# A change to a kernel

A Trainium2 kernel in raw Bass. Each change is traced through the code before it is run; then its result is given, and at the end why.

## The inputs

From the reference program:

~~~python
D_MODEL = 1024
BATCH = 1
SEQ = 1024
DEPTH = 2
POOL_WIDTH = 512
POOL_WINDOWS = (2, 4, 8, 16)
POOL_GROUP = POOL_WIDTH // len(POOL_WINDOWS)
CONV_WIDTH = 512
CONV_K = 3
AB_IN = 2 * POOL_WIDTH + 4 * CONV_WIDTH
AB_MIX = POOL_WIDTH + CONV_WIDTH
MLA_HEADS = 16
QK_NOPE = 64
QK_ROPE = 32
V_HEAD = 64
Q_LORA = 768
KV_LORA = 256
QK_HEAD = QK_NOPE + QK_ROPE
MLA_WIDTH = MLA_HEADS * V_HEAD
C_IN = Q_LORA + KV_LORA + QK_ROPE + MLA_WIDTH
ROPE_THETA = 10000.0
Q_BLOCK = 128
EPS = 1e-6
N_EVEN = (DEPTH + 1) // 2
N_ODD = DEPTH // 2
kernel_name = "hybrid_pool_shortconv_mla_trunk"
_drawn_inputs = setup_inputs
def setup_inputs(seed: int = 0) -> dict:
    key = jax.random.key(seed)
    ks = jax.random.split(key, 17)
    nrm = jax.random.normal
    f32 = jnp.float32
    x = nrm(ks[0], (BATCH, SEQ, D_MODEL), f32)
    offset = jax.random.randint(ks[1], (BATCH, 1), 0, 1024, dtype=jnp.int32)
    positions = (offset + jnp.arange(SEQ, dtype=jnp.int32)[None, :]).astype(jnp.int32)
    return {
        "x": x,
        "positions": positions,
        "norm_ab": 1.0 + 0.02 * nrm(ks[2], (N_EVEN, D_MODEL), f32),
        "w_in_ab": nrm(ks[3], (N_EVEN, D_MODEL, AB_IN), f32) * D_MODEL ** -0.5,
        "pool_w": nrm(ks[4], (N_EVEN, len(POOL_WINDOWS), POOL_GROUP, POOL_GROUP), f32) * POOL_GROUP ** -0.5,
        "pool_scale": 1.0 + 0.1 * nrm(ks[5], (N_EVEN, POOL_WIDTH), f32),
        "conv_w": nrm(ks[6], (N_EVEN, CONV_K, CONV_WIDTH), f32) * CONV_K ** -0.5,
        "w_out_ab": nrm(ks[7], (N_EVEN, AB_MIX, D_MODEL), f32) * AB_MIX ** -0.5,
        "norm_c": 1.0 + 0.02 * nrm(ks[8], (N_ODD, D_MODEL), f32),
        "w_in_c": nrm(ks[9], (N_ODD, D_MODEL, C_IN), f32) * D_MODEL ** -0.5,
        "q_lat_norm": 1.0 + 0.02 * nrm(ks[10], (N_ODD, Q_LORA), f32),
        "w_uq": nrm(ks[11], (N_ODD, Q_LORA, MLA_HEADS * QK_HEAD), f32) * Q_LORA ** -0.5,
        "kv_lat_norm": 1.0 + 0.02 * nrm(ks[12], (N_ODD, KV_LORA), f32),
        "w_ukv": nrm(ks[13], (N_ODD, KV_LORA, MLA_HEADS * (QK_NOPE + V_HEAD)), f32) * KV_LORA ** -0.5,
        "q_head_norm": 1.0 + 0.02 * nrm(ks[14], (N_ODD, QK_HEAD), f32),
        "k_head_norm": 1.0 + 0.02 * nrm(ks[15], (N_ODD, QK_HEAD), f32),
        "w_out_c": nrm(ks[16], (N_ODD, MLA_WIDTH, D_MODEL), f32) * MLA_WIDTH ** -0.5,
    }
def setup_inputs(seed=0):
    import zlib
    import numpy as np
    out = dict(_drawn_inputs(seed))
    spreads = {}
    factors = {'norm_ab': 3.122,
     'norm_c': 8.0,
     'q_lat_norm': 8.0,
     'kv_lat_norm': 8.0,
     'q_head_norm': 8.0,
     'k_head_norm': 8.0}
    for name, (base, spread) in spreads.items():
        noise = np.random.default_rng([zlib.crc32(name.encode()), seed]).standard_normal(out[name].shape)
        drawn = base * np.exp(spread * noise) if base else spread * noise
        out[name] = __import__('jax').numpy.asarray(drawn.astype(out[name].dtype))
    for name, factor in factors.items():
        out[name] = (out[name] * factor).astype(out[name].dtype)
    return out
~~~

## The kernel

This version passes the check below. Parts that the changes do not touch are left out, as marked.

~~~python
from contextlib import ExitStack
import concourse.bass as bass
import numpy as np
from concourse import mybir
F32 = mybir.dt.float32
F32R = mybir.dt.float32r
I32 = mybir.dt.int32
F16 = mybir.dt.float16
BF16 = mybir.dt.bfloat16
ACT = mybir.ActivationFunctionType
ALU = mybir.AluOpType
AX_X, AX_XY = mybir.AxisListType.X, mybir.AxisListType.XY
P = 128
BANK = 512
S = 1024
D = 1024
NT = S // P
# ... lines 18 to 23 left out
HEADS, NOPE, ROPE, VH = 16, 64, 32, 64
QKH = NOPE + ROPE
HALF = ROPE // 2
Q_LORA, KV_LORA = 768, 256
KQ, KKV = Q_LORA // P, KV_LORA // P
# ... lines 29 to 44 left out
KVG, QG = HPG * (NOPE + VH), HPG * QKH
GROUP_W = KKV * KVG + KQ * QG
def f32(ap):
    return ap.bitcast(F32)
def by_tile(dram):
    return dram.rearrange("(t p) c -> p t c", p=P)
class Chain:
    def __init__(self, eng, sem, base=0):
        self.eng, self.sem, self.base, self.n = eng, sem, base, 0
    def __call__(self, ins):
        self.n += 1
        ins.then_inc(self.sem, 1)
# ... lines 57 to 64 left out
def rsqrt(nc, link, y, t, x):
    rsqrt_guess(nc, link, y, x)
    for _ in range(3):
        rsqrt_newton(nc, link, y, t, x)
def three_passes(nc, out, w_hi, w_lo, a_hi, a_lo, first, last, resumed=False):
    nc.tensor.matmul(out, w_hi, a_hi, start=first, stop=False, skip_group_check=resumed)
    nc.tensor.matmul(out, w_hi, a_lo, start=False, stop=False, skip_group_check=resumed)
    return nc.tensor.matmul(out, w_lo, a_hi, start=False, stop=last, skip_group_check=resumed)
def phase(nc, name, ctx):
    def sb(n, shape, dt=F32):
        return ctx.enter_context(nc.sbuf_tensor(f"{name}_{n}", shape, dt))
    def ps(n, shape):
        return ctx.enter_context(nc.psum_tensor(f"{name}_{n}", shape, F32))
    def sem(n):
        return ctx.enter_context(nc.semaphore(f"{name}_{n}"))
    return sb, ps, sem
# ... lines 81 to 91 left out
class Joint:
    def __init__(self, nc, ctx, ring_at, w_place, lat_lo):
        def sem(name):
            return ctx.enter_context(nc.semaphore(f"joint_{name}"))
        def at(name, shape, dt, offset):
            return nc.alloc_sbuf_tensor_at(f"joint_{name}", shape, dt, offset=offset)
# ... lines 98 to 101 left out
        self.lat_hi = at("lat_hi", [P, KQ + KKV, S], F32R, w_place + GROUP_W * 4)
        self.lat_lo = lat_lo
        self.rstd_at = w_place + GROUP_W * 4 + (KQ + KKV) * S * 4
        half = KKV * KVG * 4
        kv_raw, uq_raw = at("kv_raw0", [P, KKV, KVG], F32, w_place), at("uq_raw0", [P, KQ, QG], F32, w_place + half)
        kv_lo, uq_lo = at("kv_lo0", [P, KKV, KVG], F32R, w_place), at("uq_lo0", [P, KQ, QG], F32R, w_place + half)
# ... lines 108 to 111 left out
        pairs = [at(f"uq_hi0_{n}", [P, 2, QG], F32R, ring_at + place * tile) for n, place in enumerate((2, 4, 5))]
        self.kv_hi0 = [kv_hi[:, k, :] for k in range(KKV)]
        self.uq_hi0 = [pairs[k // 2][:, k % 2, :] for k in range(KQ)]
def front(nc, x_t, gamma, w_in, pool_w, pool_scale, conv_w, w_out, x1_t, gamma1, w_lat, positions, q_lat_g, kv_lat_g,
          q_head_g, k_head_g, w_ukv, w_uq, ident, arena, ring_at, w_place, banks, joint, y, latent, gate, rms_qkv, q_tab,
          k_rope, k_rope_ss, gain, score_scale, rms_v, v_unscale, keep):
    sb, ps, sem = phase(nc, "front", keep)
# ... lines 119 to 127 left out
    def at(name, shape, dt, offset):
        return nc.alloc_sbuf_tensor_at(f"front_{name}", shape, dt, offset=offset)
# ... lines 130 to 133 left out
    ROW = S * 4
    x = at("x", [P, NK, S], F32, arena)
    e_rows = [arena + (8 + row) * ROW for row in (4, 6)]
    early_w = [at(f"early{n}", [P, NK, P], F32, e_rows[n]) for n in range(EARLY)]
    early_lo = [at(f"early_lo{n}", [P, NK, P], F32R, e_rows[n]) for n in range(EARLY)]
    early_hi = [at(f"early_hi{n}", [P, NK, P], F32R, e_rows[n] + ROW) for n in range(EARLY)]
    r_small = [at(f"r11_{c}", [P, 2, BANK], F16, arena + c * ROW) for c in range(CHUNKS)]
    r_wide = [at(f"r2_{c}", [P, 2, S], F16, arena + (CHUNKS + c) * ROW) for c in range(CHUNKS)]
    s_holes = [x[:, n, BANK:] for n in range(4)]
    t_form = at("t_form", [P, 3, 2, CHUNKS, BANK], F16, arena + 16 * ROW)
    set_b = at("set_b", [P, FORMS, 2, BANK], F16, arena + 24 * ROW)
    snap = at("snap", [P, 3, BANK], F32, arena + 24 * ROW + FORMS * 4 * BANK)
    raw_at = (arena + 22 * ROW, arena + 30 * ROW)
    a_four_hi, a_four_lo = [at(f"a4_{n}", [P, 4, BANK], F16, ring_at + (n * RING + 1) * NK * P * 4) for n in (1, 0)]
    a_three_hi, a_three_lo = [at(f"a3_{n}", [P, 3, BANK], F16, ring_at + (n * RING + 2) * NK * P * 4) for n in (1, 0)]
    act0_hi, act0_lo = at("act0_hi", [P, NK, S], F32R, arena + 16 * ROW), at("act0_lo", [P, NK, S], F32R, arena + 24 * ROW)
    y_hi, y_lo = at("y_hi", [P, NK, S], F32R, arena), at("y_lo", [P, NK, S], F32R, arena + 8 * ROW)
    gam_row = at("gam_row", [P, D], F32, w_place + 8 * ROW)
    t1 = at("t1", [P, BANK], F32, w_place + 10 * ROW + 6 * P * 4)
    t_raw = [[at(f"t{n}_{c}", [P, BANK], F32, w_place + row * ROW + c % 2 * (ROW // 2)) for c in range(CHUNKS)
              for row in (rows[c // 2],)] for n, rows in ((2, (0, 2)), (3, (3, 4)), (4, (8, 9)))]
    t1_hi, t1_lo = at("t1_hi", [P, CHUNKS, BANK], F16, w_place + ROW), at("t1_lo", [P, CHUNKS, BANK], F16, w_place + 5 * ROW)
    raw_later = [at(f"raw{n}", [P, 2, NK, P], F32, raw_at[n]) for n in range(2)]
    act1_hi, act1_lo = at("act1_hi", [P, NK, S], F32R, arena + 16 * ROW), at("act1_lo", [P, NK, S], F32R, arena + 24 * ROW)
# ... lines 158 to 164 stand in the diff
    pw_hi, pw_lo = at("pw_hi", [P, P], F32R, pw_at + 4 * P * 4), at("pw_lo", [P, P], F32R, pw_at + 5 * P * 4)
    x1 = [row("x1_0", 0), row("x1_1", 2), row("x1_2", 3)]
    x1_sq = [row("x1_sq0", 4), row("x1_sq1", 1)]
    sq = at("sq", [P, 2, S], F32, w_place + 4 * ROW)
    wide = at("wide", [P, KKV, KV_COLS], F32, w_place)
    squares, krt = row("squares", 8), row("krt", 9)
    TAB = NT * HALF * 4
    rest = w_place + GROUP_W * 4
    prod = at("prod", [P, 4, NT, HALF], F32, rest)
    kr = at("kr", [P, NT, ROPE], F32, rest + 4 * TAB)
    assert rest + 6 * TAB <= w_place + 4 * ROW
    ktab = at("ktab", [P, 4, NT, HALF], F32, w_place + 7 * ROW)
    trig = at("trig", [P, 2, NT, HALF], F32, w_place + 7 * ROW + 4 * TAB)
    red = at("red", [P, 2, NT, HALF], F32, w_place + 7 * ROW + 6 * TAB)
    ang, turns = at("ang", [P, NT, HALF], F32, pw_at), at("turns", [P, NT, HALF], F32, pw_at + TAB)
    kr2 = at("kr2", [P, NT, ROPE], F32, pw_at + 2 * TAB)
    scl, cw = sb("scl", [P, GROUPS]), sb("cw", [P, CONV_K, GROUPS])
    gam, gam1, gam_lat = sb("gam", [P, NK]), sb("gam1", [P, NK]), sb("gam_lat", [P, LAT])
    count, inv, head = [sb(name, [P, max(WINDOWS)]) for name in ("count", "inv", "head")]
    ones = sb("ones", [P, P])
    g_top, gs, unit = sb("g_top", [P, 1]), sb("gs", [P, NK]), sb("unit", [P, 1])
# ... lines 186 to 191 stand in the diff
    pos_i, pos, freq = sb("pos_i", [P, NT], I32), sb("pos", [P, NT]), sb("freq", [P, HALF])
    head_g, peak, over = sb("head_g", [P, 2, QKH]), sb("peak", [P, 2]), sb("over", [P, 2])
    w_peak, w_top = sb("w_peak", [P, KKV, VGROUPS]), sb("w_top", [P, VGROUPS])
    tops, top_diag, v_scale = sb("tops", [P, 1]), sb("top_diag", [P, VGROUPS]), sb("v_scale", [P, VGROUPS])
    proj = banks[:, 0:2 * RING].rearrange("p (r b) c -> p r (b c)", b=2)
    pooled = banks[:, 2 * RING:].rearrange("p b c -> p (b c)")
    small_ps = pooled[:, :BANK]
    turned_ps = pooled[:, BANK:BANK + NT * ROPE].rearrange("p (t r) -> p t r", t=NT)
    TOP_AT, SPREAD_AT = 2 * NT + P, 2 * NT + 2 * P
    w_loaded = [sem(f"w_loaded{n}") for n in range(RING)]
    early_loaded = [sem(f"early_loaded{n}") for n in range(EARLY)]
    gam_row_in, raw_in = sem("gam_row_in"), [sem(f"raw_in{n}") for n in range(2)]
    h_ready, t_added, act_high, act_low = sem("h_ready"), sem("t_added"), sem("act_high"), sem("act_low")
    row_peak, row_spread, scale_set, s_added = sem("row_peak"), sem("row_spread"), sem("scale_set"), sem("s_added")
    form_high, form_low, pair_ready = sem("form_high"), sem("form_low"), sem("pair_ready")
    snapped, c_done, c21_done, tapped, ch_ready = sem("snapped"), sem("c_done"), sem("c21_done"), sem("tapped"), sem("ch_ready")
    hi_done, lo_done, proj_ready = sem("hi_done"), sem("lo_done"), joint.proj_ready
    evacuated, lat_out = joint.evacuated, sem("lat_out")
    filled, shaped, counted = sem("filled"), sem("shaped"), sem("counted")
    gamma_in, small = sem("gamma_in"), sem("small")
    x_in = [sem(f"x_in{k}") for k in range(NK)]
    x_high, x_done, squared, added = sem("x_high"), sem("x_done"), sem("squared"), sem("added")
    summed, spread_ready, spread, rstd_set = sem("summed"), sem("spread_ready"), sem("spread"), sem("rstd_set")
# ... lines 215 to 229 left out
    SPLIT_ORDER = [0, 1, 2, 4, 5, 6, 3, 7]
    Z_PART, PAIR_PARTS = (1, 5), ((0, 2), (3, 4))
    FIRST_FORMS = 3 * CHUNKS
    s_first = [sums[:, n // 2, n % 2 * BANK:(n % 2 + 1) * BANK] for n in range(4)]
# ... lines 234 to 274 left out
    def form_split(p, i, part):
        if p % 2:
            return set_b[:, i, part]
        if i < 4:
            return (a_four_hi, a_four_lo)[part][:, i]
        return (a_three_hi, a_three_lo)[part][:, i - 4]
    def right(i, part, c):
        if i == 0:
            return r_small[c][:, part]
        if i == 1:
            return (t1_hi, t1_lo)[part][:, c]
        if i in (3, 5):
            return r_wide[c][:, part, halves[1 if i == 3 else 0]]
        return t_form[:, {2: 0, 4: 1, 6: 2}[i], part, c]
# ... lines 289 to 291 left out
    def spread_ps(p):
        return pooled[:, 0:1] if p == 0 else pair_bank(p, 5)[:, 0:1]
# ... lines 294 to 297 left out
    def product_with_rows(src):
        return src.unsqueeze(2).to_broadcast([P, NT, P])
    def sync(sp):
# ... lines 301 to 337 left out
        sp.dma_start(gam_row[:], gamma.unsqueeze(0).to_broadcast([P, D])).then_inc(gam_row_in, 16)
# ... lines 339 to 374 left out
    def gpsimd(pool):
        nc.gpsimd.memset(ones[:], 1.0).then_inc(filled, 1)
        pool.wait_ge(filled, 2)
        nc.gpsimd.affine_select(out=ident[:], in_=ident[:], compare_op=ALU.not_equal, fill=1.0,
# ... lines 379 to 384 left out
        for p in range(PAIRED):
# ... lines 386 to 394 left out
            nc.gpsimd.tensor_tensor(s2, s1, quarter[0][0], ALU.subtract).then_inc(s_added, 1)
            pool.wait_ge(s_added, 4 * p + 2)
            nc.gpsimd.tensor_tensor(s4, quarter[0][1], s2, ALU.subtract).then_inc(s_added, 1)
            nc.gpsimd.tensor_tensor(s3, quarter[0][0], quarter[1][0], ALU.subtract).then_inc(s_added, 1)
        for i, m in enumerate([1, 2, 3, 4, 5, 7]):
# ... lines 400 to 404 left out
    def scalar(act):
# ... lines 406 to 408 left out
        nc.scalar.activation(warm[:], ones[:, :NT], ACT.Copy)
# ... lines 410 to 419 left out
        def x_split(k, cols=slice(0, S)):
            act.wait_ge(x_in[k], 16)
            nc.scalar.activation(act0_hi[:, k, cols], x[:, k, cols], ACT.Copy, scale=gam[:, k:k + 1]).then_inc(x_high, 1)
# ... lines 423 to 426 left out
        def spread_out(n):
            act.wait_ge(spread, n)
            nc.scalar.activation(rstd_all[:], pooled[:], ACT.Copy).then_inc(rstd_set, 1)
# ... lines 430 to 435 left out
        def first_forms(c):
            act.wait_ge(h_ready, 2 * c + 2)
            nc.scalar.activation(r_small[c][:, 0], sums[:, 0, halves[0]], ACT.Copy).then_inc(act_high, 1)
            nc.scalar.activation(r_wide[c][:, 0], sums[:, 1], ACT.Copy).then_inc(act_high, 1)
# ... lines 440 to 473 left out
        def first_tap(g):
            act.wait_ge(ch_ready, g + 1)
            nc.scalar.activation(sums[:, 1], sums[:, 0], ACT.Copy, scale=cw[:, CONV_K - 1, g:g + 1]).then_inc(tapped, 1)
# ... lines 477 to 502 left out
        act.dma_start(head_g[:, 0], q_head_g.to_broadcast([P, QKH])).then_inc(small, 16)
        act.dma_start(head_g[:, 1], k_head_g.to_broadcast([P, QKH])).then_inc(small, 16)
# ... lines 505 to 606 left out
                        nc.scalar.activation(joint.uq_hi0[k], joint.uq_raw0[k], ACT.Copy).then_inc(w_high, 1)
    def vector(dve):
        nc.vector.memset(ident[:], 0.0).then_inc(filled, 1)
        link = Chain(dve, chain)
        def first_low(j, ks, done):
            dve.wait_ge(hi_done, done)
            nc.vector.tensor_tensor(w_lo[:, j, ks], w[:, j, ks], f32(w_hi[:, j, ks]), ALU.subtract).then_inc(lo_done, 1)
        def low(n):
            dve.wait_ge(hi_done, n + RING + 1)
            nc.vector.tensor_tensor(weight(n, 2), weight(n, 0), f32(weight(n, 1)), ALU.subtract).then_inc(lo_done, 1)
        def x_low(k, done, cols=slice(0, S)):
            dve.wait_ge(x_high, done)
            nc.vector.scalar_tensor_tensor(act0_lo[:, k, cols], x[:, k, cols], gam[:, k:k + 1],
                                           f32(act0_hi[:, k, cols]), ALU.mult, ALU.subtract).then_inc(x_done, 1)
        def add_square(k):
            total = sums[:, 0]
            dve.wait_ge(squared, k + 1)
            if k > 1:
                dve.wait_ge(added, k - 1)
            nc.vector.tensor_tensor(total, square_of(0)[:] if k == 1 else total, square_of(k)[:],
                                    ALU.add).then_inc(added, 1)
        def roots(n, ms_n, rstd_n, tmp_n, diagonal):
# ... lines 629 to 637 stand in the diff
            nc.vector.tensor_tensor(y_lo[:, k, :], y[:, k, :], f32(y_hi[:, k, :]), ALU.subtract).then_inc(y_done, 1)
        def pool_sums(g, p):
            win = WINDOWS[g]
            src, n = u, 0
            step = 1
            while step < win:
                dst = sums[:, n % 2]
                link(nc.vector.tensor_tensor(dst[:, step:], src[:, step:], src[:, :S - step], ALU.add))
                link(nc.vector.tensor_copy(dst[:, :step], src[:, :step]))
                src, n, step = dst, n + 1, 2 * step
            if p < PAIRED:
                pair_scale(p)
            link(nc.vector.tensor_scalar(head[:, :win], count[:, :win], float(win), None, ALU.min))
            link(nc.vector.reciprocal(inv[:, :win], head[:, :win]))
            link(nc.vector.tensor_tensor(head[:, :win], src[:, :win], inv[:, :win], ALU.mult))
            other = sums[:, n % 2]
            link(nc.vector.scalar_tensor_tensor(other[:, win:], src[:, win:], 1.0 / win, u[:, win:],
                                                ALU.mult, ALU.subtract))
            link(nc.vector.tensor_tensor(other[:, :win], head[:, :win], u[:, :win], ALU.subtract))
            link(nc.vector.tensor_copy(d_hi[:], other))
            nc.vector.tensor_tensor(d_lo[:], other, f32(d_hi[:]), ALU.subtract).then_inc(d_ready, 1)
        def conv(g, p):
            ch, acc = sums[:, 0], sums[:, 1]
# ... lines 661 to 679 left out
        def first_forms(c):
            low, top = sums[:, 0], sums[:, 1]
# ... lines 682 to 685 left out
            for n in range(2):
                k = c + n * CHUNKS
                nc.vector.scalar_tensor_tensor(sums[:, n], x[:, k, :], gs[:, k:k + 1], rstd_all[:],
                                               ALU.mult, ALU.mult).then_inc(h_ready, 1)
            dve.wait_ge(h_ready, 2 * c + 2)
            nc.vector.tensor_tensor(t1[:], low[:, halves[1]], low[:, halves[0]], ALU.subtract).then_inc(t_added, 1)
            nc.vector.tensor_tensor(t3, top[:, halves[1]], low[:, halves[1]], ALU.subtract).then_inc(t_added, 1)
            dve.wait_ge(t_added, 4 * c + 1)
            nc.vector.tensor_tensor(t2, top[:, halves[1]], t1[:], ALU.subtract).then_inc(t_added, 1)
            dve.wait_ge(act_high, 3 * c + 1)
            nc.vector.tensor_tensor(r_small[c][:, 1], sums[:, 0, halves[0]], r_small[c][:, 0], ALU.subtract).then_inc(act_low, 1)
            dve.wait_ge(t_added, 4 * c + 3)
            nc.vector.tensor_tensor(t4, top[:, halves[0]], t2, ALU.subtract).then_inc(t_added, 1)
            dve.wait_ge(act_high, 3 * c + 2)
            nc.vector.tensor_tensor(r_wide[c][:, 1], sums[:, 1], r_wide[c][:, 0], ALU.subtract).then_inc(act_low, 1)
            dve.wait_ge(act_high, 3 * c + 3)
            nc.vector.tensor_tensor(t1_lo[:, c], t1[:], t1_hi[:, c], ALU.subtract).then_inc(act_low, 1)
        def later_forms(n):
            for c in range(CHUNKS):
                dve.wait_ge(act_high, FIRST_FORMS + n * CHUNKS + c + 1)
                nc.vector.tensor_tensor(t_form[:, n, 1, c], t_raw[n][c][:], t_form[:, n, 0, c],
                                        ALU.subtract).then_inc(act_low, 1)
# ... lines 708 to 723 left out
        def pair_low(p, which):
            for i in which:
                dve.wait_ge(form_high, FORMS * p + i + 1)
                nc.vector.scalar_tensor_tensor(form_split(p, i, 1), form(p, i), w_scale[:, p % 2:p % 2 + 1],
                                               form_split(p, i, 0), ALU.mult, ALU.subtract).then_inc(form_low, 1)
# ... lines 729 to 734 left out
        def pooled_out(g):
            dve.wait_ge(pool_ready, g + 1)
            dve.wait_ge(silued, g + 1)
            nc.vector.scalar_tensor_tensor(y[:, g, :], pooled[:], scl[:, g:g + 1], y[:, g, :],
                                           ALU.mult, ALU.mult).then_inc(y_ready, 1)
            dve.sem_inc(mixed, 1)
        def conv_out(g):
            dve.wait_ge(silued, GROUPS + g + 1)
            nc.vector.tensor_tensor(y[:, GROUPS + g, :], sums[:, 1], y[:, GROUPS + g, :], ALU.mult).then_inc(y_ready, 1)
        def map_low(g):
            dve.wait_ge(pw_high, g + 1)
            nc.vector.tensor_tensor(pw_lo[:], pw[:, g], f32(pw_hi[:]), ALU.subtract).then_inc(pw_done, 1)
        def by_token(ap):
            return ap.unsqueeze(1).to_broadcast([P, NT, HALF])
        def angles(which):
            if which == 0:
# ... lines 751 to 753 left out
                link(nc.vector.tensor_tensor(ang[:], pos[:].unsqueeze(2).to_broadcast([P, NT, HALF]),
# ... lines 755 to 757 left out
            link(nc.vector.tensor_scalar(turns[:], turns[:], ROUND, ROUND, ALU.add, ALU.subtract))
            link(nc.vector.scalar_tensor_tensor(r, turns[:], -TWO_PI[0], ang[:], ALU.mult, ALU.add))
            for part in TWO_PI[1:]:
                link(nc.vector.scalar_tensor_tensor(r, turns[:], -part, r, ALU.mult, ALU.add))
# ... lines 762 to 765 left out
        def tables():
# ... lines 767 to 771 left out
            link(nc.vector.tensor_tensor(head_g[:], head_g[:], over[:].unsqueeze(2).to_broadcast([P, 2, QKH]),
# ... lines 773 to 777 left out
            for which, tab in ((0, q_tab), (1, ktab)):
                g1, g2 = head_g[:, which, NOPE:NOPE + HALF], head_g[:, which, NOPE + HALF:]
                for n, (g, f) in enumerate(((g1, cos), (g2, sin), (g1, sin), (g2, cos))):
                    sign = -1.0 if tab is q_tab and n == 1 else 1.0
                    link(nc.vector.scalar_tensor_tensor(tab[:, n], f, sign, by_token(g), ALU.mult, ALU.mult))
        def rope_and_roots():
# ... lines 784 to 788 left out
            link(nc.vector.tensor_tensor(kr[:], turned_ps, rstd1[:].unsqueeze(2).to_broadcast([P, NT, ROPE]),
# ... lines 790 to 794 left out
            for n, part in enumerate((x1h, x2h, x1h, x2h)):
                link(nc.vector.tensor_tensor(prod[:, n], part, ktab[:, n], ALU.mult))
            link(nc.vector.tensor_tensor(k_rope[:, :, :HALF], prod[:, 0], prod[:, 1], ALU.subtract))
            link(nc.vector.tensor_tensor(k_rope[:, :, HALF:], prod[:, 2], prod[:, 3], ALU.add))
            nc.vector.tensor_tensor(rms_v[:], rms_qkv[:, 1].unsqueeze(1).to_broadcast([P, VGROUPS, NT]),
                                    v_scale[:].unsqueeze(2).to_broadcast([P, VGROUPS, NT]), ALU.mult).then_inc(roped, 1)
        def peaks():
# ... lines 802 to 807 left out
            link(nc.vector.tensor_tensor(w_peak[:], w_peak[:], gam_lat[:, KQ:].unsqueeze(2).to_broadcast(
# ... lines 809 to 811 left out
        def top():
            dve.wait_ge(peak_turned, 1)
            link(nc.vector.tensor_reduce(tops[0:VGROUPS, :], small_ps[0:VGROUPS, TOP_AT - P:TOP_AT], AX_X, ALU.max))
            nc.vector.tensor_tensor(top_diag[0:VGROUPS, :], ident[0:VGROUPS, 0:VGROUPS],
                                    tops[0:VGROUPS, :].to_broadcast([VGROUPS, VGROUPS]), ALU.mult).then_inc(topped, 1)
# ... lines 817 to 821 left out
        def lat_low(step):
            for j in (2 * step, 2 * step + 1):
                m = EARLY_SPLIT[j]
                dve.wait_ge(lat_high, j + 1)
                nc.vector.tensor_tensor(lat_lo[:, m, :], latent[:, m, :], f32(lat_hi[:, m, :]),
                                        ALU.subtract).then_inc(joint.lat_low, 1)
        def w_low(j, lo, raw, hi):
            dve.wait_ge(w_high, j + 1)
            nc.vector.tensor_tensor(lo, raw, f32(hi), ALU.subtract).then_inc(joint.w_low, 1)
        dve.wait_ge(gamma_in, 16)
        x_low(0, 1, halves[0])
        first_low(0, first_k, 1)
        x_low(0, 2, halves[1])
        first_low(1, first_k, 2)
        first_low(2, first_k, 3)
        x_low(1, 3)
        for j in range(RING):
            first_low(j, later_k, j + RING + 1)
            x_low(j + 2, j + 4)
        for k in range(RING + 2, NK):
            x_low(k, k + 2)
            add_square(k - RING - 1)
        for k in range(NK - RING - 1, NK):
# ... lines 845 to 851 stand in the diff
        dve.wait_ge(rstd_set, 1)
        def paired():
            later_forms(0)
            dve.wait_ge(proj_ready, OUT0)
            nc.vector.tensor_tensor(y[:, OUT0 - 1, :], proj[:, ring_bank(OUT0 - 1)], rstd_all[:], ALU.mult).then_inc(evacuated, 1)
            later_forms(1)
            later_forms(2)
            for p in range(PAIRED):
                g = p // 2
                if 1 <= p < PAIRED - 1:
                    pair_peak(p + 1)
                if p % 2:
                    dve.wait_ge(c_done, 3 * p)
                    pool_sums(g, p + 1)
                elif p:
                    map_low(g)
                    pooled_out(g - 1)
                    conv(g - 1, p + 1)
                    conv_out(g - 1)
                if p == 0:
                    map_low(0)
                    pair_peak(1)
                    quarter(p, 0)
# ... lines 875 to 903 left out
        for n in range(TILES):
# ... lines 905 to 914 left out
                if RING <= n + 1 < OUT0 - 1:
                    low(n + 2)
                if RING - 1 <= n < RING - 1 + CHUNKS:
                    first_forms(n - RING + 1)
                if n == OUT0 - 3:
                    pair_peak(0)
                if n == OUT0 - 2:
                    pair_scale(0)
                    pair_low(0, range(FORMS))
            elif n < LAT0:
                m = n - OUT0
                x1_m = x1[m % RING]
                dve.wait_ge(x1_in[m % RING], 16 * (m // RING + 1))
                dve.wait_ge(proj_ready, n + 1)
                nc.vector.tensor_tensor(x1_m[:], proj[:, ring_bank(n)], x1_m[:], ALU.add).then_inc(evacuated, 1)
                dve.wait_ge(x1_high, m + 1)
                nc.vector.scalar_tensor_tensor(act1_lo[:, m, :], x1_m[:], gam1[:, m:m + 1], f32(act1_hi[:, m, :]),
                                               ALU.mult, ALU.subtract).then_inc(x1_done, 1)
                if m:
                    total = sums[:, 0]
                    dve.wait_ge(x1_squared, m + 1)
                    if m > 1:
                        dve.wait_ge(x1_added, m - 1)
# ... lines 938 to 944 stand in the diff
            elif n == LAT0 + 4:
                peaks()
            elif n == LAT0 + 5:
                tables()
            elif n == LAT0 + 6:
                top()
            elif n == LAT0 + 7:
                v_scales()
            elif n >= Z0:
                i = n - Z0
                if i == 0:
                    dve.wait_ge(rstd_set, 2)
                if i == 2:
                    rope_and_roots()
                if 3 <= i < 7:
                    lat_low(i - 3)
                if i == 6:
                    for k in range(KKV):
                        w_low(k, joint.kv_lo0[k], joint.kv_raw0[k], joint.kv_hi0[k])
                    for j, k in enumerate((2, 3)):
                        w_low(KKV + j, joint.uq_lo0[k], joint.uq_raw0[k], joint.uq_hi0[k])
                if i == 7:
                    for j, k in enumerate((0, 1, 4, 5)):
# ... lines 968 to 970 left out
    def tensor(pe):
# ... lines 972 to 975 left out
        def product(n, k, c, first, last):
            cols = slice(c * BANK, (c + 1) * BANK)
            hi, lo = operands(n)
            return three_passes(nc, proj[:, ring_bank(n), cols], weight(n, 1)[:, k], weight(n, 2)[:, k],
                                hi[:, k, cols], lo[:, k, cols], first, last)
# ... lines 981 to 993 left out
        def tile(n):
            pe.wait_ge(lo_done, n + RING + 1)
            slot_free(n)
            if n == LAT0:
                for k in range(NK):
                    pe.wait_ge(x1_done, k + 1)
                    for c in range(2):
                        last = product(n, k, c, k == 0, k == NK - 1)
            else:
                for c in range(2):
                    for k in range(NK):
                        if n == OUT0 - 1 and c == 0 and k == CHUNKS:
                            row_sum(0)
                        last = product(n, k, c, k == 0, k == NK - 1)
            last.then_inc(proj_ready, 1)
        def first_out_tiles():
            for part in (range(NK - 2), range(NK - 2, NK)):
                for n in (OUT0, OUT0 + 1):
                    if part.start == 0:
                        pe.wait_ge(lo_done, n + RING + 1)
                        slot_free(n)
                    for i in part:
                        pe.wait_ge(y_done, i + 1)
                        for c in range(2):
                            last = product(n, SPLIT_ORDER[i], c, i == 0, i == NK - 1)
                    if part.stop == NK:
                        last.then_inc(proj_ready, 1)
        def pair_product(p, i):
# ... lines 1022 to 1034 left out
            for c in range(CHUNKS):
                if p == 0 and i in (2, 4, 6):
                    pe.wait_ge(act_low, FIRST_FORMS + (i // 2 - 1) * CHUNKS + c + 1)
                cols = slice(c * P, (c + 1) * P)
                last = three_passes(nc, out, form_split(p, i, 0)[:, cols], form_split(p, i, 1)[:, cols],
                                    right(i, 0, c), right(i, 1, c), fresh and c == 0, c == CHUNKS - 1, not fresh)
            last.then_inc(pair_ready, 1)
        def row_sum(p):
# ... lines 1043 to 1045 left out
            nc.tensor.matmul(spread_ps(p), ones[:], w_row[:, p % 2:p % 2 + 1], start=True, stop=True).then_inc(row_spread, 1)
        def paired():
            for p in range(PAIRED):
                for i in range(FORMS):
                    pair_product(p, i)
                    if p + 1 < PAIRED and i == (1 if p else 4):
                        row_sum(p + 1)
                    if p % 2 and i == 5:
                        pool_map(p // 2)
        def pool_map(g):
            pe.wait_ge(pw_done, g + 1)
            pe.wait_ge(d_ready, g + 1)
            if g:
                pe.wait_ge(mixed, g)
            for c in range(2):
                cols = slice(c * BANK, (c + 1) * BANK)
                last = three_passes(nc, pooled[:, cols], pw_hi[:], pw_lo[:],
                                    d_hi[:, cols], d_lo[:, cols], True, True)
            last.then_inc(pool_ready, 1)
        def token_sums():
            for t in range(NT):
                last = nc.tensor.matmul(pooled[:, t:t + 1], sums[:, 0, t * P:(t + 1) * P], ones[:, 0:1],
                                        start=True, stop=True)
            last.then_inc(summed, 1)
        def spread_roots(n, diagonal):
# ... lines 1071 to 1077 stand in the diff
            for j in range(RING):
                if k < 2:
                    pe.wait_ge(lo_done, RING * k + j + 1)
                for c in range(2):
                    if j == 0:
                        pe.wait_ge(x_done, c + 1 if k == 0 else k + 2)
                    last = product(j, k, c, k == 0, k == NK - 1)
                if k == NK - 1:
                    last.then_inc(proj_ready, 1)
            if k == NK - 3:
# ... lines 1088 to 1094 stand in the diff
                first_out_tiles()
            elif n != OUT0 + 1:
                tile(n)
            if n == LAT0 + 5:
                pe.wait_ge(rstd_set, 2)
                pe.wait_ge(peaked, 1)
                nc.tensor.transpose(small_ps[0:VGROUPS, TOP_AT - P:TOP_AT], w_top[:], ident[:]).then_inc(peak_turned, 1)
            if n == LAT0 + 6:
                pe.wait_ge(topped, 1)
                nc.tensor.matmul(small_ps[:, SPREAD_AT:SPREAD_AT + VGROUPS], ones[0:VGROUPS, :],
                                 top_diag[0:VGROUPS, :], start=True, stop=True).then_inc(top_spread, 1)
            if n == LAT0:
                pe.wait_ge(x1_added, OUT_TILES - 1)
# ... lines 1108 to 1114 stand in the diff
                    for t in range(NT):
                        col = i * NT + t
                        nc.tensor.matmul(small_ps[:, col:col + 1], sq[:, i, t * P:(t + 1) * P], ones[:, 0:1],
                                         start=True, stop=True)
                pe.wait_ge(lat_out, LAT + 1)
                for t in range(NT):
                    last = nc.tensor.transpose(turned_ps[:, t], krt[0:ROPE, t * P:(t + 1) * P],
                                               ident[0:ROPE, 0:ROPE])
                last.then_inc(small_ready, 1)
    return sync, scalar, vector, gpsimd, tensor
class Output:
    RING = 3
    PLACES = (slice(0, 2), slice(6, 8), slice(3, 5))
    def __init__(self, nc, ctx, arena2, res_at, gate, gate_lo, w, w_lo, w_out, x1_t, out_t, banks):
        def sem(name):
            return ctx.enter_context(nc.semaphore(f"out1_{name}"))
        def at(name, shape, dt, offset):
            return nc.alloc_sbuf_tensor_at(f"out1_{name}", shape, dt, offset=offset)
        tile = S * 4
        self.nc, self.gate, self.gate_lo, self.w, self.w_lo = nc, gate, gate_lo, w, w_lo
        self.w_out, self.x1_t, self.out_t = w_out, x1_t, out_t
        self.gate_hi = [at(f"gate_hi{k}", [P, S], F32R, arena2 + (k + 1) % NK * tile) for k in range(NK)]
        self.w_hi = at("w_hi", [P, NK, NK, P], F32R, arena2 + NK * tile)
        self.res = [at(f"res{n}", [P, S], F32, res_at[n]) for n in range(self.RING)]
        self.proj = [banks[:, place].rearrange("p b c -> p (b c)") for place in self.PLACES]
# ... lines 1140 to 1156 left out
    def store(self, sp, m, c):
        n, cols = m % self.RING, self.halves[c]
        sp.wait_ge(self.added, 2 * m + c + 1)
        sp.dma_start(self.out_t[m * P:(m + 1) * P, cols], self.res[n][:, cols]).then_inc(self.stored[n], 16)
    def early_split(self, pool, n):
# ... lines 1162 to 1170 left out
        self.nc.gpsimd.tensor_tensor(lo, raw, f32(hi), ALU.subtract).then_inc(self.early_done, 1)
# ... lines 1172 to 1175 left out
    def weight_low(self, dve, m, c):
        ks = self.rows[c]
        dve.wait_ge(self.w_high, 2 * (m - 1) + c + 1)
        self.nc.vector.tensor_tensor(self.w_lo[:, m, ks], self.w[:, m, ks], f32(self.w_hi[:, m, ks]),
                                     ALU.subtract).then_inc(self.w_done, 1)
    def gate_high(self, act, k, c):
        cols = self.halves[c]
        act.wait_ge(self.gated, 2 * k + c + 1)
        self.nc.scalar.activation(self.gate_hi[k][:, cols], self.gate[:, k, cols], ACT.Copy).then_inc(self.a_high, 1)
    def gate_low(self, dve, k, c):
        cols = self.halves[c]
        dve.wait_ge(self.a_high, 2 * (k - NK // 2) + c + 1)
        self.nc.vector.tensor_tensor(self.gate_lo[:, k, cols], self.gate[:, k, cols], f32(self.gate_hi[k][:, cols]),
                                     ALU.subtract).then_inc(self.a_done, 1)
    def add(self, dve, m, c):
        n, cols = m % self.RING, self.halves[c]
# ... lines 1192 to 1194 left out
        self.nc.vector.tensor_tensor(self.res[n][:, cols], self.proj[n][:, cols], self.res[n][:, cols],
                                     ALU.add).then_inc(self.added, 1)
    def product(self, pe, m, k, c):
        cols = self.halves[c]
# ... lines 1199 to 1209 left out
        last = three_passes(self.nc, self.proj[m % self.RING][:, cols], self.w_hi[:, m, k], self.w_lo[:, m, k],
                            self.gate_hi[k][:, cols], self.gate_lo[:, k, cols], k == 0, k == NK - 1)
        if k == NK - 1:
            last.then_inc(self.projected, 1)
def heads_and_attention(nc, w_ukv, w_uq, arena2, ring_at, w_place, banks_ps, joint, rms_qkv, rms_v, q_tab, k_rope, k_rope_ss,
                        gain, qk_d, v_d, score_scale, v_unscale, ident, gate, out, keep):
    sb, ps, sem = phase(nc, "heads", keep)
# ... lines 1217 to 1220 left out
    AHEAD, BEHIND, TURN_LAG, PIECES = 2, 2, 5, 6
    ROOT_STEP, LAST_SPLIT = 3, 2
    TILE = NK * P * 4
    lat_hi_at = w_place + GROUP_W * 4
    lat_hi, lat_lo = joint.lat_hi, joint.lat_lo
    neg_max = sb("neg_max", [P, 2, NT])
    total = sb("total", [P, 2, NT])
    inv = sb("inv", [P, 2, NT])
    def at(name, shape, dt, offset):
        return nc.alloc_sbuf_tensor_at(f"heads_{name}", shape, dt, offset=offset)
    next_at = [arena2]
    def after(name, shape, dt=F32):
# ... lines 1233 to 1257 left out
    k_t = [at("k_t0", [P, 2, S], F16, ring_at + TILE), at("k_t1", [P, 2, S], F16, w_place + 2 * TILE)]
# ... lines 1259 to 1262 left out
    v_st = at("v_st", [P, NT, 2 * VH], F32, w_place)
    probs_small = at("probs_small", [P, 2, BANK], F32, w_place + TILE)
# ... lines 1265 to 1315 left out
    def roots(u, which):
        b, j = divmod(u, QUAD)
        return rs[:, b % 2, j, which].unsqueeze(2)
# ... lines 1319 to 1322 left out
    def k_turned(eng, w):
        eng.tensor_tensor(x_slot(w)[:, 1, :, NOPE:], k_rope[:, w % NT, :].unsqueeze(1).to_broadcast([P, HPG, ROPE]),
                          roots(w, 1).to_broadcast([P, HPG, ROPE]), ALU.mult)
    def times_gain(eng, w):
        nope = x_slot(w)[:, 0, :, :NOPE]
        eng.tensor_tensor(nope, nope, gain[:].unsqueeze(1).to_broadcast([P, HPG, NOPE]), ALU.mult)
# ... lines 1329 to 1451 left out
    def scalar(act):
# ... lines 1453 to 1463 left out
        def exponentials(n):
            h, i = tile_of(n)
            row = probs(n, 0, (i + 1) * P)
            act.wait_ge(s_free, n + 1)
            nc.scalar.activation(row, row, ACT.Exp, bias=neg_max[:, h % 2, i:i + 1], scale=-1.0,
# ... lines 1469 to 1543 left out
    def vector(dve):
        link = Chain(dve, chain)
        def weight_low(g, chunk):
            dve.wait_ge(w_high, NCH * (g - 1) + chunks.index(chunk) + 1)
            nc.vector.tensor_tensor(weight(kv_lo, uq_lo, g, chunk), weight(kv_raw, uq_raw, g, chunk),
                                    f32(weight(kv_hi, uq_hi, g, chunk)), ALU.subtract).then_inc(w_done, 1)
# ... lines 1550 to 1558 left out
        def root_steps(b):
            for _ in range(3):
# ... lines 1561 to 1570 left out
        def scale(w):
            q, k = x_slot(w)[:, 0], x_slot(w)[:, 1, :, :NOPE]
            nc.vector.tensor_tensor(q, q, roots(w, 0).to_broadcast([P, HPG, QKH]), ALU.mult)
            nc.vector.tensor_tensor(k, k, roots(w, 1).to_broadcast([P, HPG, NOPE]), ALU.mult).then_inc(scaled, 1)
        def head_split(w):
            dve.wait_ge(y_high, w + 1)
            nc.vector.tensor_tensor(y_slot(w)[:, :, :, P:P + QKH], x_slot(w), y_slot(w)[:, :, :, :QKH],
                                    ALU.subtract).then_inc(y_low, 1)
# ... lines 1579 to 1587 left out
        def low(n, k):
# ... lines 1589 to 1591 left out
            nc.vector.tensor_tensor(pt_lo[:, q % PIECES, :width], t_ps[:, banks[("piece", n, k)] % 3, :width],
                                    pt_hi[:, q % PIECES, :width], ALU.subtract).then_inc(pt_low, 1)
# ... lines 1594 to 1604 left out
        link(nc.vector.tensor_copy(ss_add[:, :, 1], k_rope_ss[:].unsqueeze(2).to_broadcast([P, NT, HPG])))
# ... lines 1606 to 1661 left out
    def gpsimd(pool):
        link = Chain(pool, multiplied)
        def finish(w):
# ... lines 1665 to 1669 left out
            else:
                pool.wait_ge(rooted, w // QUAD + 1)
                k_turned(nc.gpsimd, w)
                nc.gpsimd.tensor_tensor(k, k, roots(w, 1).to_broadcast([P, HPG, NOPE]), ALU.mult)
                link(nc.gpsimd.tensor_tensor(q, q, roots(w, 0).to_broadcast([P, HPG, QKH]), ALU.mult))
            times_gain(nc.gpsimd, w)
            halves = q[:, :, NOPE:].rearrange("p h (b d) -> p b h d", b=2)
            for a in range(2):
                ins = nc.gpsimd.tensor_tensor(
                    prod[:, 2 * a:2 * a + 2], halves,
                    q_tab[:, 2 * a:2 * a + 2, t, :].unsqueeze(2).to_broadcast([P, 2, HPG, HALF]), ALU.mult)
            link(ins)
# ... lines 1682 to 1684 left out
        def late_low(w):
            pool.wait_ge(y_high, w + 1)
            nc.gpsimd.tensor_tensor(y_slot(w)[:, :, :, P:P + QKH], x_slot(w), y_slot(w)[:, :, :, :QKH],
                                    ALU.subtract).then_inc(y_low_late, 1)
        def split_v(h):
# ... lines 1690 to 1696 left out
            nc.gpsimd.tensor_tensor(v2[e][:, :, VH:], st, v2[e][:, :, :VH], ALU.subtract).then_inc(v_low, 1)
        def scale_out(g):
# ... lines 1699 to 1707 left out
            nc.gpsimd.tensor_tensor(
                pair_tiles(pair, g, e), o_sum[:, g % 2].rearrange("p (a b) d -> p a b d", a=2),
                group_tiles(inv[:, h % 2], g).unsqueeze(3).to_broadcast([P, 2, 2, VH]),
# ... lines 1711 to 1742 left out
    def tensor(pe):
        def score_tile(n):
# ... lines 1745 to 1751 left out
            for kc in range(i // 4 + 1):
                ks = slice(kc * BANK, min((kc + 1) * BANK, (i + 1) * P))
                last = three_passes(nc, scores(i, ks.start, ks.stop), q_t[e][0:QKH, 0, qs],
                                    q_t[e][0:QKH, 1, qs], k_t[e][0:QKH, 0, ks], k_t[e][0:QKH, 1, ks],
                                    True, True)
            last.then_inc(s_ready, 1)
        def transposes(n, k):
# ... lines 1759 to 1764 left out
            for r, j in enumerate(pieces(tile_of(n)[1])[k]):
                last = nc.tensor.transpose(t_ps[:, b, r * P:(r + 1) * P], probs(n, j * P, (j + 1) * P), ident[:])
            last.then_inc(pt_ready, 1)
        def product(n, k):
# ... lines 1769 to 1780 left out
            for r, j in enumerate(pieces(i)[k]):
                blk = slice(r * P, (r + 1) * P)
                nc.tensor.matmul(out, pt_hi[:, q % PIECES, blk], v2[e][:, j, :], start=(j == 0), stop=False)
                last = nc.tensor.matmul(out[:, :VH], pt_lo[:, q % PIECES, blk], v2[e][:, j, :VH],
                                        start=False, stop=(j == i))
            last.then_inc(pv_done, 1)
        def turn(pair, c):
            b = bank_free(pe, ("turn", pair, c))
            pe.wait_ge(o_scaled, 4 * pair + 4)
            for r in range(4):
                last = nc.tensor.transpose(t_ps[:, b, r * P:(r + 1) * P], o_pair[:, pair % 2, 4 * c + r, :], ident[:])
            last.then_inc(o_turned, 1)
        for u in range(UNITS):
# ... lines 1794 to 1805 left out
            for k in range(KKV):
                if t == 0 and g:
                    pe.wait_ge(w_done, NCH * (g - 1) + k + 1)
                last = three_passes(nc, kv_ps[:, u % 2], lat_hi[:, KQ + k, tokens], lat_lo[:, KQ + k, tokens],
                                    kv_hi[g % 2][k], kv_lo[g % 2][k], k == 0, k == KKV - 1)
            last.then_inc(kv_ready, 1)
# ... lines 1812 to 1815 left out
            for k in range(KQ):
                if t == 0 and g:
                    pe.wait_ge(w_done, NCH * (g - 1) + KKV + k + 1)
                last = three_passes(nc, q_ps[:, u % 2, :QG], lat_hi[:, k, tokens], lat_lo[:, k, tokens],
                                    uq_hi[g % 2][k], uq_lo[g % 2][k], k == 0, k == KQ - 1)
            last.then_inc(q_ready, 1)
# ... lines 1822 to 1859 left out
def hybrid_trunk(nc, x_t, positions, norm_ab, w_in_ab, pool_w, pool_scale, conv_w, w_out_ab, norm_c, w_in_c,
# ... lines 1861 to 1864 left out
    with ExitStack() as keep:
        def sb(n, shape, dt=F32, ctx=keep):
            return ctx.enter_context(nc.sbuf_tensor(n, shape, dt))
        ident = sb("ident", [P, P])
        gain = sb("gain", [P, NOPE])
        score_scale = sb("score_scale", [P, 1])
        v_unscale = sb("v_unscale", [P, VGROUPS])
        rms_v = sb("rms_v", [P, VGROUPS, NT])
        rms_qkv = sb("rms_qkv", [P, 2, NT])
        k_rope_ss = sb("k_rope_ss", [P, NT])
        k_rope = sb("k_rope", [P, NT, ROPE])
        q_tab = sb("q_tab", [P, 4, NT, HALF])
        BIG = NK * S * 4
        base = -(-nc.sbuf_base // 32) * 32
        sb("arena01", [P, 2, NK, S])
# ... lines 1880 to 1883 left out
        with ExitStack() as layers:
            sb("arena23", [P, 2, NK, S], F32, layers)
            ring_at = base + 4 * BIG
            w_place = -(-(ring_at + 6 * NK * P * 4) // 32) * 32
            joint = Joint(nc, layers, ring_at, w_place, big(1, "lat_lo", F32R))
            sb("ring_and_work", [P, (joint.rstd_at + S * 4 - nc.sbuf_base) // 4], F32, layers)
            banks = layers.enter_context(nc.psum_tensor("banks", [P, 8, BANK], F32))
            first = front(nc, x_t, norm_ab[0], w_in_ab[0], pool_w[0], pool_scale[0], conv_w[0], w_out_ab[0], x1_t,
                          norm_c[0], w_in_c[0], positions[0], q_lat_norm[0], kv_lat_norm[0], q_head_norm, k_head_norm,
                          w_ukv[0], w_uq[0], ident, base, ring_at, w_place, banks, joint, big(1, "y"), latent, gate,
# ... lines 1894 to 1897 left out
            second = heads_and_attention(nc, w_ukv[0], w_uq[0], base + 2 * BIG, ring_at, w_place, banks, joint, rms_qkv,
                                         rms_v, q_tab, k_rope, k_rope_ss, gain, qk_d, v_d, score_scale, v_unscale, ident,
                                         gate, out, layers)
            with nc.Block() as block:
                @block.sync
                def _(sp):
# ... lines 1904 to 1906 left out
                def _(act):
# ... lines 1908 to 1910 left out
                def _(dve):
# ... lines 1912 to 1914 left out
                def _(pool):
# ... lines 1916 to 1918 left out
                def _(pe):
# ... lines 1920 to 1936 left out
~~~

## The check

Each version is built for the chip and then run in the instruction-level simulator with its race detector on. The run must end, and the outputs must be finite and agree with the reference within bounds. A version can fail by a data race, a semaphore race, a deadlock, NaN or inf, wrong values, a read of memory that it has not written, or a refusal by the build. The simulator fills memory that was never written with NaN and refuses most reads of bytes that still belong to an earlier tile. The race detector takes semaphore waits and drains, with what follows from them, as order. Queue order serves between TensorE's matmuls and transposes, except in the row-tile case below; on another engine it does not order a compute instruction's write after an earlier compute instruction's read, whatever the distance. It also counts as data races, when nothing orders them, two engines on one PSUM bank and 32-partition quadrant, reads included; two matmuls from different row tiles of one tiling mode into one bank and quadrant; and two Pool instructions in which different Q7 cores both read or both write the same 16 partitions, the cores being counted from each operand's start partition. A wait on an engine's compute instruction covers its earlier compute instructions. Most reads of SBUF or PSUM bytes last written under another tensor's name are refused, padding included.

## Change 1, to the kernel above

~~~diff
--- before.py
+++ after.py
@@ -158,7 +158,7 @@
     def row(name, n, dt=F32):
         return at(name, [P, S], dt, w_place + n * ROW)
     u, za, hb, bb, cb, zb = [row(name, n) for n, name in enumerate(("u", "za", "hb", "bb", "cb", "zb"))]
-    sums = at("sums", [P, 2, S], F32, w_place + 6 * ROW)
+    sums, sums_r = [at(name, [P, 2, S], dt, w_place + 6 * ROW) for name, dt in (("sums", F32), ("sums_r", F32R))]
     d_hi, d_lo, rstd_all = row("d_hi", 8, F32R), row("d_lo", 9, F32R), at("rstd_all", [P, S], F32, joint.rstd_at)
     pw_at = w_place + 10 * ROW
     pw = at("pw", [P, GROUPS, P], F32, pw_at)
@@ -186,6 +186,7 @@
     w_row, w_size, w_scale, unscale = [sb(name, [P, 2]) for name in ("w_row", "w_size", "w_scale", "unscale")]
     warm = sb("warm", [P, NT])
     ms0, rstd0, tmp0 = sb("ms0", [P, NT]), sb("rstd0", [P, NT]), sb("tmp0", [P, NT])
+    rstd_hi, rstd_lo, ones_r = sb("rstd_hi", [P, NT], F32R), sb("rstd_lo", [P, NT], F32R), ones[:].bitcast(F32R)
     ms1, rstd1, tmp1 = sb("ms1", [P, NT]), sb("rstd1", [P, NT]), sb("tmp1", [P, NT])
     eps1 = sb("eps1", [P, NT])
     ms, tmp = sb("ms", [P, 2, NT]), sb("tmp", [P, 2, NT])
@@ -629,9 +630,13 @@
             dve.wait_ge(summed, n)
             link(nc.vector.tensor_scalar(ms_n[:], pooled[:, :NT], 1.0 / D, EPS, ALU.mult, ALU.add))
             rsqrt(nc, link, rstd_n[:], tmp_n[:], ms_n[:])
-            nc.vector.tensor_tensor(diagonal.rearrange("p (t c) -> p t c", t=NT),
-                                    ident[:].unsqueeze(1).to_broadcast([P, NT, P]),
-                                    product_with_rows(rstd_n[:]), ALU.mult).then_inc(spread_ready, 1)
+            link(nc.vector.tensor_copy(rstd_hi[:], rstd_n[:]))
+            link(nc.vector.tensor_tensor(rstd_lo[:], rstd_n[:], f32(rstd_hi[:]), ALU.subtract))
+            for part, row in ((rstd_hi, diagonal), (rstd_lo, 1 - diagonal)):
+                ins = nc.vector.tensor_tensor(sums_r[:, row].rearrange("p (t c) -> p t c", t=NT),
+                                              ident[:].unsqueeze(1).to_broadcast([P, NT, P]),
+                                              product_with_rows(f32(part[:])), ALU.mult)
+            ins.then_inc(spread_ready, 1)
         def y_low(i):
             dve.wait_ge(y_high, i + 1)
             k = SPLIT_ORDER[i]
@@ -845,7 +850,7 @@
             add_square(k)
         low(RING)
         dve.wait_ge(shaped, 1)
-        roots(1, ms0, rstd0, tmp0, sums[:, 1])
+        roots(1, ms0, rstd0, tmp0, 1)
         input_scale()
         dve.wait_ge(counted, 1)
         dve.wait_ge(small, SMALL)
@@ -938,7 +943,7 @@
                     nc.vector.tensor_tensor(total, x1_sq[0][:] if m == 1 else total, x1_sq[m % 2][:],
                                             ALU.add).then_inc(x1_added, 1)
             elif n == LAT0 + 1:
-                roots(2, ms1, rstd1, tmp1, sums[:, 0])
+                roots(2, ms1, rstd1, tmp1, 0)
                 link(nc.vector.tensor_scalar(eps1[:], ms1[:], EPS, None, ALU.mult))
             elif n in (LAT0 + 2, LAT0 + 3):
                 angles(n - LAT0 - 2)
@@ -1071,7 +1076,8 @@
             pe.wait_ge(spread_ready, n)
             for c in range(2):
                 cols = slice(c * BANK, (c + 1) * BANK)
-                last = nc.tensor.matmul(pooled[:, cols], ones[:], diagonal[:, cols], start=True, stop=True)
+                nc.tensor.matmul(pooled[:, cols], ones_r, sums_r[:, diagonal, cols], start=True, stop=False)
+                last = nc.tensor.matmul(pooled[:, cols], ones_r, sums_r[:, 1 - diagonal, cols], start=False, stop=True)
             last.then_inc(spread, 1)
         pe.wait_ge(filled, 2)
         for k in range(NK):
@@ -1088,7 +1094,7 @@
                 pe.wait_ge(added, NK - 1)
                 token_sums()
             if k == NK - 2:
-                spread_roots(1, sums[:, 1])
+                spread_roots(1, 1)
         for n in range(RING, TILES):
             if n == OUT0:
                 paired()
@@ -1108,7 +1114,7 @@
                 pe.wait_ge(mixed, GROUPS)
                 token_sums()
             if n == LAT0 + 2:
-                spread_roots(2, sums[:, 0])
+                spread_roots(2, 0)
             if n == Z0 + 1:
                 pe.wait_ge(lat_summed, LAT - 2)
                 for i in range(2):
~~~

### Trace

1. Hunks in order.
 - `sums_r` (F32R, [P, 2, S]) is a second name over `sums`, at `w_place + 6 * ROW`, which is rows 6 and 7.
 - `rstd_hi` and `rstd_lo` ([P, 8], F32R) are new tensors. `ones_r` is a bitcast of `ones`.
 - `roots` now makes hi and lo of `rstd_n` and writes two diagonals: hi into `sums_r[:, diagonal]`, lo into `sums_r[:, 1 - diagonal]`. `spread_ready` is raised by the second only.
 - The calls `roots(1, ..., 1)` and `roots(2, ..., 0)` pass a row number instead of an AP.
 - `spread_roots` issues two F32R matmuls per 512-column half into `pooled`. Its calls pass 1 and 0.

2. Space. Two [P, 8] fp32 tensors add 64 bytes per partition. `sums_r` adds nothing, being placed at a fixed offset. No total is formed here.

3. Values. rstd = hi + lo, and each product with `ident` keeps one non-zero entry per column. Summing over the partitions with ones gives hi, then hi + lo in fp32 PSUM. 1.0 is exact in a narrower float. This is at least as accurate as the split products elsewhere in the kernel.

4. PSUM. Per half: `start=True, stop=False` over row `diagonal`, then `start=False, stop=True` over the other row. `cols` is 0:512 or 512:1024, one bank each. By the Trainium skill's PSUM page, `first_mm` clears the bits of its own bank and quadrants, and the second matmul then adds. The two groups sit in different banks and each closes before the next begins. The accumulation is correct.

5. Operands. Does `ones_r` read bytes of another tensor? It is a bitcast of `ones` itself, which `memset(ones[:], 1.0)` wrote, and PE has `pe.wait_ge(filled, 2)`. Both matmul operands are F32R in SBUF. Whether the builder wants F32R bytes produced by an F32R write is something the Trainium skill does not say, so nothing is rested on it.

6. New DVE ops. `tensor_copy(rstd_hi)` goes through `link`, then `rstd_lo` through `link`; each later op follows the chain's wait. The two diagonal products write different rows. The second one's increment covers the first, since a wait on an engine's compute instruction covers its earlier compute instructions. At the second call, `rstd_hi` is rewritten long after `spread` 1 and `rstd_set` 1.

7. First use, n = 1: hi in row 1 (as before), lo in row 0. Row 0 held the running total of squares. Its readers are `add_square` on DVE and `token_sums` on PE. PE waits `added` at NK - 1 = 7 before `token_sums`, and `roots` begins with `dve.wait_ge(summed, 1)`. Both reads are therefore complete before row 0 is overwritten. Afterwards `dve.wait_ge(rstd_set, 1)` precedes `first_forms`, and `rstd_set` is raised after `act.wait_ge(spread, 1)`, so PE's reads are over before `sums[:, n]` is rewritten. `first_forms` writes both rows as `sums` before reading them under that name. This call closes.

8. Second use, n = 2: hi in row 0, lo in row 1. Row 0 held the x1 total, read by `token_sums`, and `summed` at 2 covers that. Row 1's earlier reader is `conv_out`, which reads `sums[:, 1]` and raises `y_ready`. The later y splits feed `pe.wait_ge(y_done, i + 1)`, so the output products, and `summed` 2 behind them, appear to follow it (the ACT line is left out). The writes into row 1 look safe against what came before.

9. Now what comes after, in row 1's bytes. Row 1 is `w_place + 7 * ROW`. With TAB = 8 * 16 * 4 = 512 bytes and ROW = 4096:
 - `ktab` at `w_place + 7 * ROW`: bytes 0 to 2047 of the row.
 - `trig` at `+ 4 * TAB`: bytes 2048 to 3071.
 - `red` at `+ 6 * TAB`: bytes 3072 to 4095.
 Together these three tensors cover exactly the row that now holds the lo diagonal. Before the change the second diagonal was `sums[:, 0]`, row 6, which they do not touch.

10. Is the PE read of `sums_r[:, 1]` ordered before DVE refills that row? DVE runs `roots(2, ...)` at n = LAT0 + 1, then the `eps1` link, then `angles(0)` at LAT0 + 2 and `angles(1)` at LAT0 + 3, then `peaks`, and `tables` at LAT0 + 5. `angles` writes `r` by `scalar_tensor_tensor(r, turns[:], ...)`. The line that binds `r` is left out, but `red` is shaped [P, 2, NT, HALF], one part per `which`, and neither `ang` nor `turns` is `r`. `tables` then writes `tab[:, n]` with `tab` = `ktab`, on bytes 0 to 2047 of the row.

11. Which waits stand between? `link` waits on DVE's own chain. The printed DVE wait for the spread is `dve.wait_ge(rstd_set, 2)` at `i == 0`, that is n = Z0, after all of these branches. `top` waits `peak_turned` at LAT0 + 6, which follows PE's `rstd_set` 2, but it too comes after `angles` and `tables`. The left-out parts of `angles` could hold waits on inputs; no printed line holds DVE for `spread` 2 there.

12. PE side. `spread_roots(2, 0)` stands at n == LAT0 + 2, after `tile(n)`, so PE first runs tiles LAT0 + 1 and LAT0 + 2, each of 2 * 8 * 3 = 48 matmuls of 512 columns. At about 216 ns each that is roughly 10 µs a tile. DVE's `angles` needs only a few 128-element operations after `spread_ready`, so it can write `red` well before PE reads. For c = 1 PE reads columns 512 to 1023 of row 1, bytes 2048 to 4095, which include `red` at 3072 to 4095. The overlapping write and read sit on two engines with no order between them: `spread_ready` only orders the diagonal before PE, not PE before `angles`.

13. Consequences if `red` lands first: PE would multiply angle residues into tokens 768 to 1023 of the rstd row, and those bytes would carry the name `red`, so a refused read is possible too. That symptom depends on timing, while the missing order holds on every schedule.

14. Remaining place: the hi diagonal in row 6 has no new overlay at LAT0 + 2. `sq` spans rows 4 and 5, and `squares` is row 8.

15. Weighing: the numerics, PSUM use and first call hold. The second call puts the lo diagonal in a row that `red`, `trig` and `ktab` reuse with no printed wait for PE's read. The forecast is a data race between DVE's angle writes and PE's read of `sums_r[:, 1]`; a refused stale read is the nearest alternative.

Verdict before the run: it fails with a data race (chance of passing: 5 in 100).

### Result

The version failed with a data race.

~~~text
RaceCondition: Single-core race (core 0)
READ(front_sums_r_118) without proper synchronization with prior op WRITE(front_red_138) which is DVE instruction #358, but this READ is only synchronized with DVE instructions through #348.
Prior Instruction I-3474 : DVE TensorScalarPtr wait:S[front_chain]>=122 out=[dt.float32@front_red_138_set:[[256, 128], [1, 128]]] in=[dt.float32@front_red_138_set:[[256, 128], [1, 128]], 3.141592502593994, -3.141592502593994] op0=AluOpType.min reverse0=False op1=AluOpType.max reverse1=False apply_transpose=False is_tensor_scalar_addr=False is_scalar_tensor_tensor=False is_tensor_tensor_scan=False negate_second_output=False  update:S[front_chain]++1
Current Instruction I-7770 :  PE Matmult out=[dt.float32@banks_set+3584:[[4096, 128], [1, 512]]] in=[dt.float32r@front_sums_r_118_set+1536:[[2048, 128], [1, 512]], dt.float32r@front_ones_set:[[128, 128], [1, 128]]] start_tensor_calc=False stop_tensor_calc=True tile_size=(128, 128) tile_position=(0, 0)  update:S[front_spread]++1
~~~

## Trying a fix

Steps 10 to 12 found it. The read at `front_sums_r` + 1536 is row 1, columns 512 to 1023, in `spread_roots(2, 0)`; DVE #358 clamped `front_red` there while that read is ordered only through #348. DVE must wait for `spread` 2 before `angles`.

~~~diff
--- before.py
+++ after.py
@@ -947,4 +947,5 @@
                 link(nc.vector.tensor_scalar(eps1[:], ms1[:], EPS, None, ALU.mult))
             elif n in (LAT0 + 2, LAT0 + 3):
+                dve.wait_ge(spread, 2)
                 angles(n - LAT0 - 2)
             elif n == LAT0 + 4:
~~~

Both diagonal rows are read before `spread` reaches 2, so `red`, and the later `trig` and `ktab` writes behind the angles, follow those reads. The risk is deadlock: PE first runs tiles LAT0 + 1 and LAT0 + 2. Their low splits likely precede this branch, in left-out lines, and bank slots were evacuated by DVE at earlier tiles. Nothing printed makes PE need the angles that early. Chance of passing: 88 in 100.

The patched version passed the check.

The pass confirms that the added wait orders PE's reads of both diagonal rows before the angle writes, and that it does not deadlock; the patched version was not run on a chip. It cures the fault and keeps the whole change. It gives up the overlap of DVE's angles with PE's tiles `LAT0 + 1` and `LAT0 + 2`. The forecast's early low splits were a guess at left-out lines, borne out only in that nothing hung. That the `trig` writes follow the angles rested on left-out lines too; the pass bears it out for the check. The wait's second execution, at `LAT0 + 3`, adds no order.

## Why change 1 failed

The deciding rule is from the Trainium skill's architecture page: the engines run in parallel and synchronise only through semaphores. `spread_ready` carries order from DVE to PE, and nothing carried it back before the angles.

Before the change no such wait was needed there, because the second diagonal lay in row 6, away from these tables. On a chip PE could read angle residues instead of the lo diagonal, giving wrong rstd values (not run).

The trace in hindsight. Step 9 decided it by laying `ktab`, `trig` and `red` over row 7; steps 10 to 12 followed the absent wait to PE's c = 1 read. Recounted, 512, 3072 to 4095 and 48 matmuls hold.

Steps 10 and 11 rested on the unseen binding of `r` and left-out parts of `angles`. The message settles that `red` is written without order against PE's read. Step 8 leaned on a left-out ACT line; the patched version keeps the lo diagonal in row 1 and passed, which bears out its conclusion. Step 12's 10 µs applied a bf16 matmul gap to F32R operands, an estimate no run shows. Step 5's doubt about `ones_r` is settled for the build and the simulator: the patched version keeps it and passed.

To carry over. When a change gives a second buffer to a cross-engine hand-off, list every tensor placed over its bytes and find the wait, or chain of waits, that orders each next writer after the other engine's read, since the old buffer's safety may have come only from its place.
